# A change to a kernel

A Trainium2 kernel in Tile. Each change is traced through the code before it is run; then its result is given, and at the end why.

## The inputs

From the reference program:

~~~python
D_MODEL = 1024
BATCH = 1
SEQ = 128
DEPTH = 2
DEC_BATCH = 1
DEC_SEQ = 512
PAST_LEN = 128
GRID_W = 64
N_EVEN = (DEPTH + 1) // 2
N_ODD = DEPTH // 2
D_FF = 2816
N_MOD = 9
A_HEADS = 4
A_DK = 128
A_DV = 128
A_W = A_HEADS * A_DK
B_HEADS = 4
B_DK = 64
B_DV = 128
B_QK = B_HEADS * B_DK
B_V = B_HEADS * B_DV
GATE_RANK = 16
GLA_TAU = 16.0
CHUNK = 64
AB_SPLIT = (A_W, A_W, A_W, A_W, A_W, B_QK, B_QK, B_V, B_V, GATE_RANK, GATE_RANK)
AB_IN = sum(AB_SPLIT)
AB_OUT = A_W + B_V
C_HEADS = 16
C_KV_HEADS = 4
C_GROUPS = C_HEADS // C_KV_HEADS
C_HEAD_DIM = 64
C_Q = C_HEADS * C_HEAD_DIM
C_KV = C_KV_HEADS * C_HEAD_DIM
C_SPLIT = (C_Q, C_KV, C_KV)
C_IN = C_Q + 2 * C_KV
WINDOW = 128
BLOCK = 128
ROPE_AXIS_DIM = C_HEAD_DIM // 2
ROPE_FREQS = ROPE_AXIS_DIM // 2
ROPE_BASE = 10000.0
ALPHA = (2.0 * DEPTH) ** 0.25
BETA = (8.0 * DEPTH) ** -0.25
LN_EPS = 1e-5
RMS_EPS = 1e-6
NEG_BIG = -1e30
kernel_name = "hybrid_hgrn2_gla_swa_prefix_dit_step"
~~~

The reference program's inputs, by name, type and shape:

~~~text
x_prompt: float32 [1, 128, 1024]
x_sample: float32 [1, 512, 1024]
state_hgrn: float32 [1, 1, 2, 4, 128, 128]
state_gla: float32 [1, 1, 2, 4, 64, 128]
cache_k: float32 [1, 1, 128, 4, 64]
cache_v: float32 [1, 1, 128, 4, 64]
c: float32 [1, 1024]
c_ctx: float32 [1024]
w_mod: float32 [2, 1024, 9216]
b_mod: float32 [2, 9216]
ln_g: float32 [2, 3, 1024]
ln_b: float32 [2, 3, 1024]
ffn_w1: float32 [2, 2, 1024, 2816]
ffn_w3: float32 [2, 2, 1024, 2816]
ffn_w2: float32 [2, 2, 2816, 1024]
w_in_ab: float32 [1, 1024, 4128]
hgrn_lb: float32 [2, 2, 512]
gla_gate_up: float32 [1, 2, 16, 256]
gla_gate_b: float32 [1, 2, 256]
norm_a: float32 [1, 128]
norm_b: float32 [1, 128]
w_out_ab: float32 [1, 1024, 1024]
w_qkv_c: float32 [1, 1024, 1536]
sink_c: float32 [1, 16]
w_out_c: float32 [1, 1024, 1024]
~~~

## The kernel

This version passes the check below. Parts that the changes do not touch are left out, as marked.

~~~python
import math
from contextlib import ExitStack, nullcontext
import numpy as np
import concourse.bass as bass
import concourse.tile as tile
from concourse import mybir
from concourse._compat import with_exitstack
F32 = mybir.dt.float32
F32R = mybir.dt.float32r
BF16 = mybir.dt.bfloat16
U8 = mybir.dt.uint8
AF = mybir.ActivationFunctionType
ALU = mybir.AluOpType
AX = mybir.AxisListType
P = 128
D = 1024
KT = D // P
NTT = 5
NTOK = NTT * P
FF = 2816
FT = FF // P
# ... lines 22 to 29 stand in the diff
def tile_backbone(ctx, tc, A):
    nc = tc.nc
    PS = bass.MemoryType.PSUM
    const = ctx.enter_context(tc.tile_pool(name="const", bufs=1))
    xp = ctx.enter_context(tc.tile_pool(name="xp", bufs=1))
    hp = ctx.enter_context(tc.tile_pool(name="hp", bufs=1))
    gp = ctx.enter_context(tc.tile_pool(name="gp", bufs=1))
    lnp = ctx.enter_context(tc.tile_pool(name="lnp", bufs=2))
    rawp = ctx.enter_context(tc.tile_pool(name="rawp", bufs=2))
    wp = ctx.enter_context(tc.tile_pool(name="wp", bufs=4))
    sm = ctx.enter_context(tc.tile_pool(name="sm", bufs=4))
    pst = ctx.enter_context(tc.tile_pool(name="pst", bufs=2, space=PS))
    def cload(name, shape, src, dt=F32):
# ... lines 43 to 45 left out
    self32 = lnp.tile([4, 2, P], F32, tag="hf", name="self32")
    nc.sync.dma_start(self32, A["sel"])
    ident = cload("ident", [P, P], A["ident"])
    x = [xp.tile([P, D], F32, name=f"x{t}") for t in range(NTT)]
    sel = const.tile([4, 2, P], F32R, name="sel")
# ... lines 51 to 53 left out
    bmod = cload("bmod", [P, 2, 72], A["bmod"])
    lncol = cload("lncol", [P, 2, 6, KT], A["lncol"])
    modc = [const.tile([P, 2, 72], F32, name=f"modc{l}") for l in range(2)]
# ... lines 57 to 61 left out
    def split(raw, dst, eng=None):
        nc.scalar.copy(dst[:, 0], raw)
        (eng or nc.vector).tensor_tensor(dst[:, 1], raw, dst[:, 0].bitcast(F32), op=ALU.subtract)
    def wunit(src, pool=None, eng=None):
        raw = rawp.tile([P, D], F32, tag="raw", name="raw")
        nc.sync.dma_start(raw, src)
        w = (pool or wp).tile([P, 2, D], F32R, tag="w", name="w")
        split(raw, w, eng)
        return w
    def mm3(out, lhi, llo, rhi, rlo, start, stop, **kw):
        nc.tensor.matmul(out, lhi, rhi, start=start, stop=False, **kw)
        nc.tensor.matmul(out, lhi, rlo, start=False, stop=False, **kw)
        nc.tensor.matmul(out, llo, rhi, start=False, stop=stop, **kw)
    hcur = {}
    def new_h():
        hcur["h"] = hp.tile([P, 2, KT, NTOK], F32R, tag="h", name="h")
    def mod_dot(l, ch, raw, cb, mp):
        for v in range(2):
            j = mp.tile([P, D], BF16, tag="junk", name="junk")
            nc.vector.scalar_tensor_tensor(j, raw, 1.0, cb[v], op0=ALU.mult, op1=ALU.mult,
                                           accum_out=modc[l][:, v, ch:ch + 1])
    def mod_chunk(l, ch, cb, mp):
        raw = lnp.tile([P, D], F32, tag="hf", name="mraw")
        with after_pow():
            nc.sync.dma_start(raw, A["wmod"][l, ch])
        mod_dot(l, ch, raw, cb, mp)
    def mod_part_done(l, part):
# ... lines 89 to 112 stand in the diff
    def affine_cols(i, l, part_shift, part_scale, ln):
        ab = abc[i]
# ... lines 115 to 142 stand in the diff
                    nc.scalar.activation(hf[:, k], ps[:, i], AF.Identity,
                                         bias=ab[:, v, 1, k:k + 1], scale=ab[:, v, 0, k:k + 1])
            qs = slice(q * 4, q * 4 + 4)
            hi = h[:, 0, qs, sl]
            nc.vector.tensor_copy(hi, hf[:, qs])
            nc.vector.tensor_tensor(h[:, 1, qs, sl], hf[:, qs], hi.bitcast(F32), op=ALU.subtract)
    def ln_rows(ln, pool, tag, bufs):
        rows = []
        for i in range(2):
            t = pool.tile([P, D], F32, tag=tag, name="lnbc", bufs=bufs)
            nc.gpsimd.dma_start(t, A["lnrow"][ln, i].unsqueeze(0).to_broadcast([P, D]))
            rows.append(t)
        return rows
    stats = {}
    def half_stats(t, dh):
        if t not in stats:
            stats[t] = sm.tile([P, 2, 6], F32, tag=f"bst{t}", name=f"bst{t}", bufs=1)
        nc.vector.bn_stats(stats[t][:, dh], x[t][:, dh * 512:(dh + 1) * 512])
# ... lines 161 to 173 stand in the diff
        for h in range(2):
            sl = slice(h * 512, h * 512 + 512)
            nc.vector.scalar_tensor_tensor(xt[:, sl], xt[:, sl], mv[:, 0:1], rows[0][:, sl],
                                           op0=ALU.subtract, op1=ALU.mult)
        for h in range(2):
            sl = slice(h * 512, h * 512 + 512)
            if t < 4:
                nc.scalar.activation(xt[:, sl], xt[:, sl], AF.Copy, scale=rs)
                nc.gpsimd.tensor_tensor(xt[:, sl], xt[:, sl], rows[1][:, sl], op=ALU.add)
            else:
                nc.vector.scalar_tensor_tensor(xt[:, sl], xt[:, sl], rs, rows[1][:, sl], op0=ALU.mult, op1=ALU.add)
            nc.sync.dma_start(out[:, sl], xt[:, sl])
    def ln_affine(ln, steps=(0, 1)):
        for i in steps:
            op = (ALU.mult, ALU.add)[i]
            r = lnp.tile([P, D], F32, tag="hf", name="lnbc")
            nc.sync.dma_start(r, A["lnrow"][ln, i].unsqueeze(0).to_broadcast([P, D]))
            for t in range(NTT):
                for h in range(2):
                    sl = slice(h * 512, h * 512 + 512)
                    nc.gpsimd.tensor_tensor(x[t][:, sl], x[t][:, sl], r[:, sl], op=op)
    def fold(t, dh, ps, gate, first, last, eng=None):
        sl = slice(dh * 512, dh * 512 + 512)
        v = 1 if t == 4 else 0
        tmp = sm.tile([P, 512], F32, tag="ftmp", name="ftmp", bufs=2)
        state["dve"] = nc.vector.tensor_tensor(tmp, ps, gate[:, v, sl], op=ALU.mult).ins
        if first:
            nc.vector.scalar_tensor_tensor(x[t][:, sl], x[t][:, sl], ALPHA, tmp, op0=ALU.mult, op1=ALU.add)
        else:
# ... lines 203 to 232 stand in the diff
            for q in range(2):
                ps = psu.tile([P, 512], F32, tag="u", name="cbps")
                nc.tensor.matmul(ps, self32[:, v], crow[:, q * 512:(q + 1) * 512], start=True, stop=True)
# ... lines 236 to 256 stand in the diff
    lb = const.tile([P, 2, 2, 4], F32, name="lb")
    mx = sm.tile([P, 2, 4], F32, tag="lbm", name="lbm")
    nc.vector.tensor_tensor(mx, lbr[:, :, 0], lbr[:, :, 1], op=ALU.max)
    for i in range(2):
        nc.vector.tensor_tensor(lbr[:, :, i], lbr[:, :, i], mx, op=ALU.subtract)
    nc.scalar.activation(lbr, lbr, AF.Exp)
    nc.vector.tensor_tensor(mx, lbr[:, :, 0], lbr[:, :, 1], op=ALU.add)
    nc.vector.reciprocal(mx, mx)
    nc.vector.tensor_tensor(lb[:, 0], lbr[:, :, 0], mx, op=ALU.mult)
    nc.vector.tensor_scalar(lb[:, 1], lb[:, 0], -1.0, 1.0, op0=ALU.mult, op1=ALU.add)
    def ffn(li, gate_spec, fillers, nxt, ln, outs=None):
# ... lines 268 to 274 stand in the diff
            cb = []
            for v in range(2 if fillers and li > 0 else 0):
                t = cp.tile([P, D], F32, tag="cb", name="cb", bufs=2)
                with after_pow():
# ... lines 279 to 300 stand in the diff
                return w
            def temp(tag="m"):
                return et.tile([P, HALF], F32, tag=tag, name=tag, bufs=4 if tag == "m" else 2)
            def combos():
                sub, plus = ALU.subtract, ALU.add
                for k in range(4):
                    r = lambda name, part: R[name][:, part, k].bitcast(F32)
                    def terms(eng, a, *rest):
                        dst = temp()
                        for op, b in rest:
                            ins = eng.tensor_tensor(dst, a, b, op=op).ins
                            a = dst
                        return dst, ins
                    def fin(name, raw, eng):
                        hi = R[name][:, 0, k]
                        nc.scalar.copy(hi, raw)
                        eng.tensor_tensor(R[name][:, 1, k], raw, hi.bitcast(F32), op=sub)
                    t1, _ = terms(nc.vector, r("T1", 0), (sub, r("B11", 0)), (sub, r("B11", 1)), (plus, r("T1", 1)))
                    t3, ins = terms(nc.gpsimd, r("B22", 0), (sub, r("T1", 0)), (plus, r("B22", 1)), (sub, r("T1", 1)))
                    t2, _ = terms(nc.vector, r("B22", 0), (sub, t1), (plus, r("B22", 1)))
                    t4, _ = terms(nc.vector, r("B21", 0), (sub, t2), (plus, r("B21", 1)))
                    fin("T2", t2, nc.vector)
                    fin("T3", t3, nc.gpsimd)
                    fin("T4", t4, nc.vector)
                    fin("T1", t1, nc.vector)
                return ins
            def gsplit(gt, v, fi, j):
                sl = slice(j * HALF, (j + 1) * HALF)
# ... lines 329 to 354 stand in the diff
                X, Y, Z = {}, {}, {}
                def comb(dst, a, b, op):
                    (nc.vector if lead and li > 0 else nc.gpsimd).tensor_tensor(dst, a, b, op=op)
                def prods(banks, w, name, start):
                    for m in range(2):
                        if start:
                            banks[m] = psu.tile([P, 512], F32, tag="u", name="aps")
                        r = R[name]
                        for k in range(4):
                            o = m * 512 + k * P
                            mm3(banks[m][:, :HALF], w[:, 0, o:o + P], w[:, 1, o:o + P], r[:, 0, k], r[:, 1, k],
                                start and k == 0, k == 3, skip_group_check=True)
                def add(dst, a, b, op=ALU.add):
# ... lines 368 to 374 stand in the diff
                def m5_done():
                    for m in range(2):
                        add(wv[m], m1[m], Z[m][:, :HALF])
                def c11():
                    v = temp("s")
                    nc.scalar.activation(v, X[0][:, :HALF], AF.Silu)
                    hidden(v, X[1][:, :HALF], 0, 0)
                def m6_done():
                    for m in range(2):
                        add(u2[m], Y[m][:, :HALF], m1[m])
                def summed(v, banks, i, j):
# ... lines 386 to 412 left out
                if not lead:
                    s4 = wsplit(r12)
                    prods(X, a12, "B21", False)
                    c11()
                    a22 = wsplit(r22)
                    prods(Y, s2, "T2", True)
                    m6_done()
                else:
                    a22 = wsplit(r22)
                prods(Y, s3, "T3", False)
                summed(wv, Y, 1, 1)
                prods(Z, s4, "B22", False)
# ... lines 425 to 497 stand in the diff
            for ch in range(8):
                def f(cb, cp, l=l, p=p, ch=ch):
                    mod_chunk(l, p * 8 + ch, cb, cp)
                    if ch == 7:
                        mod_part_done(l, p)
                fl.append(f)
        return fl
    def out_proj(src, ots, gate, first, psp, tag, last=False, ab=None, tiles=range(NTT)):
        us = {kt: wunit(src[kt]) for kt in ots}
        for t in tiles:
            sl = slice(t * P, (t + 1) * P)
            for dh in range(2):
                ps = psp.tile([P, 512], F32, tag=tag, name="ops")
# ... lines 511 to 517 stand in the diff
        h = hcur["h"]
        for g in groups:
            sl = slice(g * HALF, (g + 1) * HALF)
            ps = psp.tile([P, 512], F32, tag=tag, name="pps")
            for k in range(KT):
                mm3(ps[:, :HALF], w[:, 0, k * P:(k + 1) * P], w[:, 1, k * P:(k + 1) * P],
                    h[:, 0, k, sl], h[:, 1, k, sl], k == 0, k == KT - 1)
            evac(ps[:, :HALF], g * HALF, HALF)
    def proj_tm(ws, psp, tag, evac, tiles=range(NTT)):
        h = hcur["h"]
# ... lines 528 to 535 left out
    def mixer_ab(nxt, ln):
        with ExitStack() as c2:
            ep = c2.enter_context(tc.tile_pool(name="mep", bufs=1))
            c1 = c2.enter_context(tc.tile_pool(name="mc1", bufs=1))
            tp = c2.enter_context(tc.tile_pool(name="mtp", bufs=1))
# ... lines 541 to 556 left out
                    mf = lnp.tile([P, 512], F32, tag="hf", name="mf")
# ... lines 558 to 566 left out
            def scan_unit(q, k, la, d, scale):
                if d == 0:
                    nc.vector.tensor_tensor_scan(la, rsm[:, 0:NTOK], la, 0.0, op0=ALU.mult, op1=ALU.add)
                    last = 63
                else:
                    nc.vector.tensor_tensor_scan(la[:, ::-1], rsm[:, 1:NTOK + 1][:, ::-1], la[:, ::-1], 0.0,
                                                 op0=ALU.mult, op1=ALU.add)
                    last = 0
# ... lines 575 to 596 left out
            def intra(units, r0, rn, v, h, t0, n):
                for d in range(2):
                    qd, ki = units[d][0], units[d][1]
                    ps = psc.tile([P, 4, P], F32, tag="c", name="atps")
                    for i in range(n):
                        sl = slice((t0 + i) * P, (t0 + i + 1) * P)
# ... lines 603 to 781 left out
            def C(u, sample):
                t0, n, order = (0, 4, samp) if sample else (4, 1, prom)
                heads = heads_of(u)
                outs = [intra(un[u], r0, rn, v, h, t0, n) for (r0, rn, h, v) in heads]
                for d in range(2):
                    chain(order[d], d, st0[u][:, d] if sample else None, heads, un[u][d], outs, t0,
                          None if sample else saver(u))
                opened[u, sample] = outs
            def F(u, sample):
                pi = u // 2 if u < 4 else u - 2
                t0, n = (0, 4) if sample else (4, 1)
                if pi not in ots:
                    ots[pi] = {}
                    tags = ("f", "k", "f", "k") if pi == 3 else ("ot",) * 4
                    for h in range(2):
                        ots[pi][2 * pi + h] = [tp.tile([P, NTOK], F32R, tag=tags[2 * h + i], name="ot",
                                                       bufs=2 if pi == 3 else 4) for i in range(2)]
                for (r0, rn, h, v), o in zip(heads_of(u), opened.pop((u, sample))):
                    finish(o, t0, n, h, sgl[pi], *ots[pi][2 * pi + h])
            def DD(pi):
                out_proj(A["wout_ab"], ots[pi], keep["gate"], pi == 0, psp, "p")
            def CF(u, sample):
                C(u, sample)
                F(u, sample)
            PA(0)
            keep["gate"] = gate_tile(0, 5, False)
# ... lines 808 to 825 left out
            C(3, True)
            V(2)
            F(3, True)
            CF(3, False)
            PB(0)
            DD(1)
            C(4, True)
            SG(2)
            F(4, True)
# ... lines 835 to 845 stand in the diff
    def mixer_c(nxt, ln):
        with ExitStack() as c2:
            c1 = c2.enter_context(tc.tile_pool(name="cc1", bufs=1))
            tp = c2.enter_context(tc.tile_pool(name="ctp", bufs=1))
            psu = c2.enter_context(tc.tile_pool(name="psu", bufs=6, space=PS))
            tab = c1.tile([P, 2, 4, 64], F32, name="tab")
            nc.gpsimd.dma_start(tab, A["rope"])
# ... lines 853 to 864 left out
            def rope(dst, ps, t):
                cos = tab[:, 0, t:t + 1].to_broadcast([P, 4, 64])
                nc.vector.tensor_tensor(dst, ps, cos, op=ALU.mult)
                tmp = tp.tile([P, 4, 64], F32, tag="rt", name="rt", bufs=2)
                s5 = ps.rearrange("p h (a z f) -> p h a z f", a=2, z=2)
                d5 = tmp.rearrange("p h (a z f) -> p h a z f", a=2, z=2)
                sn = tab[:, 1, t].rearrange("p (a z f) -> p a z f", a=2, z=2)
                for z in range(2):
                    nc.vector.tensor_tensor(d5[:, :, :, z], s5[:, :, :, 1 - z],
                                            sn[:, :, z].unsqueeze(1).to_broadcast([P, 4, 2, 16]), op=ALU.mult)
                nc.vector.tensor_tensor(dst, dst, tmp, op=ALU.add)
            def keys(kr, pos):
# ... lines 877 to 883 stand in the diff
                    for i in range(4):
                        nc.tensor.transpose(ps[:, i], ks[:, q * 2 + i // 2, i % 2].bitcast(F32), ident)
                    nc.scalar.copy(kS[:, q * 2:q * 2 + 2, :, pos],
                                   ps.rearrange("p (a b) e -> p a b e", a=2))
            kc = tp.tile([P, 4, 64], F32, tag="kr", name="kc", bufs=2)
            nc.gpsimd.dma_start(kc, A["cache_k"])
            keys(kc, POS["c"])
            nc.gpsimd.dma_start(vt[:, 5], A["cache_v"].rearrange("p h e -> p (h e)"))
            def k_evac(ps, t):
                kr = tp.tile([P, 4, 64], F32, tag="kr", name="kr", bufs=2)
                pv = ps.rearrange("p (h e) -> p h e", h=4)
                if t < 4:
                    rope(kr, pv, t)
                    keys(kr, POS[t])
                else:
                    nc.scalar.copy(kr, pv)
                    nc.gpsimd.dma_start(A["new_k"], kr)
                    keys(kr, POS["p"])
            def v_evac(ps, t):
                nc.scalar.copy(vt[:, t], ps)
# ... lines 904 to 910 stand in the diff
            keep = {}
            wq, wo, qSs, prs, ots, qsts = {}, {}, {}, {}, {}, {}
            def stage_a(u):
                j, t = divmod(u, NTT)
                if t == 0:
                    wq[j] = [wunit(A["wqkv"][4 + j * 2 + i]) for i in range(2)]
                o = t * P
                ps = psu.tile([P, 512], F32, tag="u", name="qps")
                for k in range(KT):
# ... lines 920 to 940 left out
            def stage_b(u, e):
# ... lines 942 to 954 left out
                banks = []
# ... lines 956 to 973 left out
                nm = sm.tile([P, 2], F32, tag="nm", name="nm")
# ... lines 975 to 979 left out
                for i in range(2):
                    nc.scalar.activation(pr[:, i, :W], banks[i][:, :W], AF.Exp, scale=0.125,
                                         bias=nm[:, i:i + 1], accum_out=rsum[:, i:i + 1])
# ... lines 983 to 986 left out
            def stage_c(u):
# ... lines 988 to 1006 left out
                src = po[:, :256].rearrange("p (a b) -> p a b", a=2)
# ... lines 1008 to 1011 left out
            def stage_d(u):
                j, t = divmod(u, NTT)
                if t == 0:
                    wo[j] = [wunit(A["wout_c"][2 * j + i]) for i in range(2)]
                    if j == 3:
                        keep["ab"] = affine_cols(*nxt)
                        new_h()
                ot = ots.pop(u)
                for dh in range(2):
                    ps = psu.tile([P, 512], F32, tag="u", name="ops")
# ... lines 1022 to 1028 stand in the diff
            for s in range(-3, NU + 2):
                if s == -1:
                    ln_affine(ln - 1)
                    keep["gate"] = gate_tile(1, 5, False)
                if s + 3 < NU:
                    stage_a(s + 3)
                if 0 <= s + 1 < NU:
# ... lines 1036 to 1046 left out
    outs = [A["y_sample"][t * P:(t + 1) * P, :] for t in range(4)] + [A["y_prompt"]]
# ... lines 1048 to 1052 left out
    ffn(3, (1, 8), [], None, 5, outs)
_OUTS = [("y_prompt", (128, 1024)), ("y_sample", (512, 1024)), ("new_hgrn", (2, 4, 128, 128)),
         ("new_gla", (2, 4, 64, 128)), ("new_k", (128, 4, 64)), ("new_v", (128, 4, 64))]
def _layout(i):
    f = lambda a: np.ascontiguousarray(a, dtype=np.float32)
    a = {}
    a["x"] = f(np.concatenate([i["x_sample"][0], i["x_prompt"][0]], 0))
    a["cvec"] = f(np.stack([i["c"][0], i["c_ctx"]]))
# ... lines 1061 to 1067 stand in the diff
    a["lnrow"] = f(ln.transpose(1, 0, 2))
    a["lncol"] = f(ln.reshape(2, 6, KT, P).transpose(3, 0, 1, 2))
    w13 = np.stack([i["ffn_w1"].reshape(4, D, FF), i["ffn_w3"].reshape(4, D, FF)], 1)
    w13 = w13.reshape(4, 2, 2, 4, P, FT // 2, 2, P)
    a["w13"] = f(w13.transpose(0, 5, 6, 2, 4, 1, 3, 7).reshape(4, FT // 2, 2, 2, P, D))
    w2 = i["ffn_w2"].reshape(4, FT // 2, 2, P, 2, 512)
    a["w2"] = f(w2.transpose(0, 1, 4, 3, 2, 5).reshape(4, FT // 2, 2, P, D))
    w = i["w_in_ab"][0]
    def fm(c0, n=P):
        u = np.zeros((D, P), np.float32)
# ... lines 1078 to 1130 left out
def kernel(**inputs):
# ... lines 1132 to 1135 left out
    A = {}
    for name, arr in _layout({k: np.asarray(v) for k, v in inputs.items()}).items():
        arrays[f"in_{name}"] = arr
        A[name] = nc.dram_tensor(f"in_{name}", arr.shape, mybir.dt.from_np(arr.dtype), kind="ExternalInput").ap()
    for name, shape in _OUTS:
        A[name] = nc.dram_tensor(f"out_{name}", shape, F32, kind="ExternalOutput").ap()
# ... lines 1142 to 1148 left out
~~~

## The check

Each version is built for the chip and then run in the instruction-level simulator with its race detector on. The run must end, and the outputs must be finite and agree with the reference within bounds. A version can fail by a data race, a semaphore race, a deadlock, NaN or inf, wrong values, a read of memory that it has not written, or a refusal by the build. The simulator fills memory that was never written with NaN and refuses most reads of bytes that still belong to an earlier tile. Tile gives a tile its slot at its first write; tiles of one tag take their slots in the order in which the code first writes them, while other ready work may be reordered; a deadlock over slots is found when the kernel is built.

## Change 1, to the kernel above

~~~diff
--- before.py
+++ after.py
@@ -22,8 +22,8 @@
 ALPHA = 4.0 ** 0.25
 LN_EPS = 1e-5
 RMS_EPS = 1e-6
-FPARTS = (2, 1, 2, 2, 2, 2)
-PLAIN = (3, 1, 1, 1)
+DOWN = {1: (0, 1), 3: (2,), 4: (3, 4), 6: (5, 6), 8: (7, 8), 10: (9, 10)}
+PLAIN = (2, 1, 1, 1)
 HALF = NTOK // 2
 NCH = NTOK // 64
 @with_exitstack
@@ -89,24 +89,26 @@
         sl = slice(part * 8, part * 8 + 8)
         for v in range(2):
             nc.vector.tensor_tensor(modc[l][:, v, sl], modc[l][:, v, sl], bmod[:, l, sl], op=ALU.add)
-    def gate_tile(l, part, half):
+    def gate_tile(l, part, half, pool=None):
         g = gp.tile([P, 2, D], F32, tag="gate", name="gate")
         gs = sm.tile([P, 8, 2, 2], F32R, tag="gs", name="gs", bufs=1)
         for v in range(2):
             col = modc[l][:, v, part * 8:part * 8 + 8]
             nc.scalar.copy(gs[:, :, v, 0], col)
             nc.vector.tensor_tensor(gs[:, :, v, 1], col, gs[:, :, v, 0].bitcast(F32), op=ALU.subtract)
-        row = lnp.tile([4, 2, 512], F32R, tag="hf", name="grow")
         for q in range(2):
+            if pool is None:
+                row = lnp.tile([4, 512], F32R, tag="hf", name="grow")
+            else:
+                row = pool.tile([4, 512], F32R, tag="junk", name="grow")
             pt = pst.tile([4, 512], F32, tag="t", name="gpt")
             for i in range(4):
                 nc.tensor.transpose(pt[:, i * P:(i + 1) * P],
                                     gs[:, q * 4 + i].rearrange("p a b -> p (a b)").bitcast(F32), ident)
-            nc.scalar.copy(row[:, q], pt)
-        for v in range(2):
-            for q in range(2):
+            nc.scalar.copy(row, pt)
+            for v in range(2):
                 ps = pst.tile([P, 512], F32, tag="t", name="gps")
-                nc.tensor.matmul(ps, sel[:, v], row[:, q], start=True, stop=True)
+                nc.tensor.matmul(ps, sel[:, v], row, start=True, stop=True)
                 nc.scalar.activation(g[:, v, q * 512:(q + 1) * 512], ps, AF.Copy, scale=0.5 if half else 1.0)
         return g
     abc = [const.tile([P, 2, 2, KT], F32, name=f"abc{i}") for i in range(2)]
@@ -115,28 +117,24 @@
         for v in range(2):
             s = modc[l][:, v, part_scale * 8:part_scale * 8 + 8]
             sh = modc[l][:, v, part_shift * 8:part_shift * 8 + 8]
-            if ln is None:
-                nc.vector.tensor_scalar(ab[:, v, 0], s, 1.0, None, op0=ALU.add)
-                nc.vector.tensor_copy(ab[:, v, 1], sh)
-            else:
-                gcol, bcol = lncol[:, 0, ln], lncol[:, 1, ln]
-                nc.vector.scalar_tensor_tensor(ab[:, v, 0], s, 1.0, gcol, op0=ALU.add, op1=ALU.mult)
-                nc.vector.scalar_tensor_tensor(ab[:, v, 1], s, 1.0, bcol, op0=ALU.add, op1=ALU.mult)
-                nc.vector.tensor_tensor(ab[:, v, 1], ab[:, v, 1], sh, op=ALU.add)
+            gcol, bcol = lncol[:, 0, ln], lncol[:, 1, ln]
+            nc.vector.scalar_tensor_tensor(ab[:, v, 0], s, 1.0, gcol, op0=ALU.add, op1=ALU.mult)
+            nc.vector.scalar_tensor_tensor(ab[:, v, 1], s, 1.0, bcol, op0=ALU.add, op1=ALU.mult)
+            nc.vector.tensor_tensor(ab[:, v, 1], ab[:, v, 1], sh, op=ALU.add)
         return ab
-    def to_hidden(t, src, ab, both=False):
+    def to_hidden(t, src, ab, quarters=(0, 1), both=False):
         v = 1 if t == 4 else 0
         h = hcur["h"]
         sl = slice(t * P, (t + 1) * P)
         hf = lnp.tile([P, KT, P], F32, tag="hf", name="hf")
-        for q in range(2):
+        for q in quarters:
             ps = pst.tile([P, 4, P], F32, tag="t", name="trps")
             for i in range(4):
                 k = q * 4 + i
                 nc.tensor.transpose(ps[:, i], src[:, k * P:(k + 1) * P], ident)
             for i in range(4):
                 k = q * 4 + i
-                if both and q == 1:
+                if both and i % 2 == 1:
                     nc.vector.tensor_scalar(hf[:, k], ps[:, i], ab[:, v, 0, k:k + 1], ab[:, v, 1, k:k + 1],
                                             op0=ALU.mult, op1=ALU.add)
                 else:
@@ -161,13 +159,27 @@
     def layer_norm(t, ab, rows=None, out=None, hidden=True):
         xt = x[t]
         mv = sm.tile([P, 2], F32, tag="mv", name="mv")
-        nc.vector.bn_aggr(mv, stats.pop(t))
         ve = sm.tile([P, 1], F32, tag="ve", name="ve")
-        nc.vector.tensor_scalar(ve, mv[:, 1:2], LN_EPS, None, op0=ALU.add)
+        if t in stats:
+            nc.vector.bn_aggr(mv, stats.pop(t))
+            nc.vector.tensor_scalar(ve, mv[:, 1:2], LN_EPS, None, op0=ALU.add)
+        else:
+            nm = sm.tile([P, 1], F32, tag="nmr", name="nmr")
+            j = rows[2].tile([P, D], BF16, tag="junk", name="junk")
+            nc.scalar.activation(j, xt, AF.Copy, accum_out=mv[:, 0:1])
+            nc.vector.tensor_scalar(nm, mv[:, 0:1], -1.0 / D, None, op0=ALU.mult)
+            nc.vector.tensor_scalar(mv[:, 0:1], mv[:, 0:1], 1.0 / D, None, op0=ALU.mult)
+            j = rows[2].tile([P, D], BF16, tag="junk", name="junk")
+            nc.scalar.activation(j, xt, AF.Square, bias=nm, accum_out=mv[:, 1:2])
+            nc.vector.tensor_scalar(ve, mv[:, 1:2], 1.0 / D, LN_EPS, op0=ALU.mult, op1=ALU.add)
         rs = sm.tile([P, 1], F32, tag="rs", name="rs")
         pow_mhalf(rs, ve, 1)
         if out is None:
-            nc.vector.tensor_scalar(xt, xt, mv[:, 0:1], rs, op0=ALU.subtract, op1=ALU.mult)
+            nm = sm.tile([P, 1], F32, tag="nmr", name="nmr")
+            nc.vector.tensor_scalar(nm, mv[:, 0:1], rs, -1.0, op0=ALU.mult, op1=ALU.mult)
+            for h in range(2):
+                sl = slice(h * 512, h * 512 + 512)
+                nc.scalar.activation(xt[:, sl], xt[:, sl], AF.Identity, bias=nm, scale=rs)
             if hidden:
                 to_hidden(t, xt, ab)
             return
@@ -203,30 +215,23 @@
             (eng or nc.vector).tensor_tensor(x[t][:, sl], x[t][:, sl], tmp, op=ALU.add)
         if last:
             half_stats(t, dh)
-    def start_mod(cp, tq, psu):
+    def start(cp, tq, psu, raws):
         crow = lnp.tile([4, D], F32, tag="hf", name="crow")
         nc.sync.dma_start(crow, A["crow"])
         cc = sm.tile([P, KT, 2], F32, tag="cc", name="cc", bufs=1)
         nc.scalar.dma_start(cc, A["ccol"])
-        shift, scale = [], []
-        def load(dst, src, i, t):
-            v = t.rearrange("p a b -> p (a b)")[:, 0:2 * D].bitcast(F32).rearrange("p (a b) -> p a b", a=2)
-            nc.sync.dma_start(v, src[2 * i:2 * i + 2].rearrange("a p d -> p a d"))
-            dst.append(v)
-        wm = A["wmod"][0, 8:16]
-        wt = lambda pool: pool.tile([P, 2, D], F32R, tag="w", name="wst")
         st = tq.tile([P, 6 * 4 * HALF], F32R, tag="t", name="tst")
-        stv = [st[:, i * 2 * D:(i + 1) * 2 * D].rearrange("p (a b) -> p a b", a=2) for i in range(3)]
-        load(scale, wm, 0, wt(wp))
-        load(shift, A["wshift"], 0, wt(wp))
-        load(scale, wm, 1, wt(wp))
-        load(scale, wm, 2, wt(wp))
-        load(shift, A["wshift"], 1, stv[0])
-        load(scale, wm, 3, gp.tile([P, 2, D], F32, tag="gate", name="wst"))
-        load(shift, A["wshift"], 2, stv[1])
-        load(shift, A["wshift"], 3, stv[2])
-        for t in range(NTT):
-            nc.sync.dma_start(x[t], A["x"][t * P:(t + 1) * P, :])
+        flat = [wp.tile([P, 2, D], F32R, tag="w", name="wst").rearrange("p a b -> p (a b)") for _ in range(4)]
+        flat += [st[:, i * 2 * D:(i + 1) * 2 * D] for i in range(3)]
+        flat.append(gp.tile([P, 2, D], F32, tag="gate", name="wst").rearrange("p a b -> p (a b)"))
+        stage = [f.bitcast(F32).rearrange("p (a b) -> p a b", a=2) for f in flat]
+        for q in range(2):
+            for i in range(4):
+                nc.sync.dma_start(stage[q * 4 + i], A["wstart"][q, 2 * i:2 * i + 2].rearrange("a p d -> p a d"))
+            if q == 0:
+                for t in range(NTT):
+                    nc.sync.dma_start(x[t], A["x"][t * P:(t + 1) * P, :])
+            raws(q)
         cb = []
         for v in range(2):
             t = cp.tile([P, D], F32, tag="cb", name="cb", bufs=2)
@@ -236,21 +241,27 @@
                 nc.scalar.activation(t[:, q * 512:(q + 1) * 512], ps, AF.Silu)
             cb.append(t)
         nc.scalar.activation(cc, cc, AF.Silu)
-        ps = [psu.tile([P, 512], F32, tag="u", name="mps") for _ in range(2)]
-        for k in range(KT):
-            for q in range(2):
-                nc.tensor.matmul(ps[q][0:2], cc[:, k], shift[k // 2][:, k % 2, q * 512:(q + 1) * 512],
-                                 start=k == 0, stop=k == KT - 1)
-            mod_dot(0, 8 + k, scale[k // 2][:, k % 2], cb, cp)
-        row = lnp.tile([2, D], F32, tag="hf", name="mrow")
+        new_h()
+        ab = abc[0]
         for q in range(2):
-            nc.scalar.copy(row[:, q * 512:(q + 1) * 512], ps[q][0:2])
-        pt = pst.tile([P, KT, 2], F32, tag="t", name="mpt")
-        for k in range(KT):
-            nc.tensor.transpose(pt[:, k], row[:, k * P:(k + 1) * P], ident[0:2, 0:2])
-        for v in range(2):
-            nc.vector.tensor_tensor(modc[0][:, v, 0:8], pt[:, :, v], bmod[:, 0, 0:8], op=ALU.add)
-        mod_part_done(0, 1)
+            ps = [psu.tile([P, 512], F32, tag="u", name="mps") for _ in range(2)]
+            for k in range(KT):
+                for i in range(2):
+                    nc.tensor.matmul(ps[i][0:2], cc[:, k], stage[q * 4 + k // 2][:, k % 2, i * 512:(i + 1) * 512],
+                                     start=k == 0, stop=k == KT - 1)
+            row = lnp.tile([2, D], F32, tag="hf", name="mrow")
+            for i in range(2):
+                nc.scalar.copy(row[:, i * 512:(i + 1) * 512], ps[i][0:2])
+            pt = pst.tile([P, KT, 2], F32, tag="t", name="mpt")
+            for k in range(KT):
+                nc.tensor.transpose(pt[:, k], row[:, k * P:(k + 1) * P], ident[0:2, 0:2])
+            ks = slice(q * 4, q * 4 + 4)
+            for v in range(2):
+                nc.vector.tensor_tensor(ab[:, v, 1, ks], pt[:, 0:4, v], bmod[:, 0, ks], op=ALU.add)
+                nc.vector.scalar_tensor_tensor(ab[:, v, 0, ks], pt[:, 4:8, v], 1.0, bmod[:, 0, 8 + q * 4:12 + q * 4],
+                                               op0=ALU.add, op1=ALU.add)
+            for t in range(NTT):
+                to_hidden(t, x[t], ab, (q,), True)
         return cb
     lbr = const.tile([P, 2, 2, 4], F32, name="lbr")
     nc.gpsimd.dma_start(lbr, A["hgrn_lb"])
@@ -268,7 +279,7 @@
         with ExitStack() as c2:
             rawp2 = c2.enter_context(tc.tile_pool(name="rawp2", bufs=2))
             tq = c2.enter_context(tc.tile_pool(name="tq", bufs=1))
-            gq = c2.enter_context(tc.tile_pool(name="gq", bufs=1))
+            gq = c2.enter_context(tc.tile_pool(name="gq", bufs=2))
             et = c2.enter_context(tc.tile_pool(name="et", bufs=1))
             cp = c2.enter_context(tc.tile_pool(name="cp", bufs=1))
             psu = c2.enter_context(tc.tile_pool(name="psu", bufs=6, space=PS))
@@ -279,22 +290,22 @@
                     nc.gpsimd.dma_start(t, A["cvec"][v].unsqueeze(0).to_broadcast([P, D]))
                 nc.scalar.activation(t, t, AF.Silu)
                 cb.append(t)
-            if li == 0:
-                cb = start_mod(cp, tq, psu)
-                ab = affine_cols(0, 0, 0, 1, None)
-                new_h()
-                for t in range(NTT):
-                    to_hidden(t, x[t], ab, True)
-            h = hcur["h"]
-            tt = tq.tile([P, 6 * 4 * HALF], F32R, tag="t", name="tt").rearrange("p (j a k n) -> p j a k n", j=3, a=2, k=4)
-            R = {"B11": h[:, :, 0:4, 0:HALF], "B21": h[:, :, 4:8, 0:HALF], "B22": h[:, :, 4:8, HALF:],
-                 "T1": h[:, :, 0:4, HALF:], "T2": tt[:, 0], "T3": tt[:, 1], "T4": tt[:, 2]}
             count = {"raw": 0}
+            first = {}
             def rawtile(src):
                 count["raw"] += 1
                 t = (rawp2 if count["raw"] % 4 < 2 else rawp).tile([P, D], F32, tag="raw", name="raw")
                 nc.sync.dma_start(t, src)
                 return t
+            def first_raws(j):
+                for i in range(2):
+                    first[i, j] = rawtile(A["w13"][li, 0, i, j])
+            if li == 0:
+                cb = start(cp, tq, psu, first_raws)
+            h = hcur["h"]
+            tt = tq.tile([P, 6 * 4 * HALF], F32R, tag="t", name="tt").rearrange("p (j a k n) -> p j a k n", j=3, a=2, k=4)
+            R = {"B11": h[:, :, 0:4, 0:HALF], "B21": h[:, :, 4:8, 0:HALF], "B22": h[:, :, 4:8, HALF:],
+                 "T1": h[:, :, 0:4, HALF:], "T2": tt[:, 0], "T3": tt[:, 1], "T4": tt[:, 2]}
             def wsplit(raw):
                 w = wp.tile([P, 2, D], F32R, tag="w", name="w")
                 split(raw, w)
@@ -329,26 +340,34 @@
                 hi = gt[:, 0, fi, sl]
                 nc.scalar.copy(hi, v)
                 state["dve"] = nc.vector.tensor_tensor(gt[:, 1, fi, sl], v, hi.bitcast(F32), op=ALU.subtract).ins
-            def plain(p, gt, s):
-                src = A["w13"][li, p]
-                ws = [[wsplit(rawtile(src[i, j])) for j in range(2)] for i in range(2)]
-                for g in range(2):
-                    sl = slice(g * HALF, (g + 1) * HALF)
+            def plain(p, gt):
+                ws = {}
+                for j in range(2):
                     for i in range(2):
-                        pp = []
-                        for m in range(2):
-                            ps = psu.tile([P, 512], F32, tag="u", name="aps")
-                            for k in range(KT):
-                                w = ws[i][k // 4]
-                                o = m * 512 + (k % 4) * P
-                                mm3(ps[:, :HALF], w[:, 0, o:o + P], w[:, 1, o:o + P], h[:, 0, k, sl], h[:, 1, k, sl],
-                                    k == 0, k == KT - 1)
-                            pp.append(ps)
-                        v = temp("s")
-                        nc.scalar.activation(v, pp[0][:, :HALF], AF.Silu)
-                        nc.vector.tensor_tensor(v, v, pp[1][:, :HALF], op=ALU.mult)
-                        gsplit(gt, v, 2 * s + i, g)
-            def pair(p, gt, s, lead):
+                        ws[i, j] = wsplit(first[i, j] if (p, li) == (0, 0) else rawtile(A["w13"][li, p, i, j]))
+                banks = {}
+                def part(g, i, j):
+                    w = ws[i, j]
+                    for m in range(2):
+                        if j == 0:
+                            banks[g, i, m] = psu.tile([P, 512], F32, tag="u", name="aps")
+                        for k in range(4):
+                            o = m * 512 + k * P
+                            r = h[:, :, 4 * j + k, g * HALF:(g + 1) * HALF]
+                            mm3(banks[g, i, m][:, :HALF], w[:, 0, o:o + P], w[:, 1, o:o + P], r[:, 0], r[:, 1],
+                                j + k == 0, j == 1 and k == 3)
+                order = [(g, i) for g in range(2) for i in range(2)]
+                early = 3 if (p, li) == (0, 0) else 0
+                for g, i in order[:early]:
+                    part(g, i, 0)
+                for n, (g, i) in enumerate(order):
+                    for j in range(1 if n < early else 0, 2):
+                        part(g, i, j)
+                    v = temp("s")
+                    nc.scalar.activation(v, banks[g, i, 0][:, :HALF], AF.Silu)
+                    nc.vector.tensor_tensor(v, v, banks[g, i, 1][:, :HALF], op=ALU.mult)
+                    gsplit(gt, v, i, g)
+            def pair(p, gt, lead):
                 src = A["w13"][li, p]
                 r11, r21, r22, r12 = (rawtile(src[i, j]) for i, j in ((0, 0), (1, 0), (1, 1), (0, 1)))
                 m1, wv, u2 = ([temp(tag) for m in range(2)] for tag in ("m", "v", "u"))
@@ -368,7 +387,7 @@
                     nc.vector.tensor_tensor(dst, a, b, op=op)
                 def hidden(a, b, i, j):
                     add(a, a, b, ALU.mult)
-                    gsplit(gt, a, 2 * s + i, j)
+                    gsplit(gt, a, i, j)
                 def m1_done():
                     for m in range(2):
                         nc.scalar.copy(m1[m], X[m][:, :HALF])
@@ -425,73 +444,77 @@
                 summed(u2, Z, 0, 1)
                 prods(Y, a22, "T4", False)
                 summed(m1, Y, 1, 0)
-            p0 = 0
             todo = list(fillers)
             ntodo = len(todo)
+            NP = FT // 2
             def run_fillers(n):
                 share = n / (NP - 2) if li == 0 else (n - 2) / (NP - 4)
                 with tc.issue_after(state["dve"]):
-                    while todo and ntodo - len(todo) < ntodo * share:
+                    while todo and ntodo - len(todo) < max(ntodo * share, 8 if li == 0 else 0):
                         todo.pop(0)(cb, cp)
-            gate = None
-            rows = None
-            ab_next = None
-            NP = FT // 2
-            for pi, np_ in enumerate(FPARTS):
-                gt = gq.tile([P, 2, 2 * max(FPARTS), NTOK], F32R, tag="g", name="g")
-                for s in range(np_):
-                    if p0 + s < PLAIN[li]:
-                        plain(p0 + s, gt, s)
-                        if p0 + s == 0 and li > 0:
-                            gate = gate_tile(*gate_spec, True)
-                    else:
-                        lead = p0 + s == PLAIN[li]
-                        if lead:
-                            t3_done = combos()
-                            if li > 0:
-                                with tc.issue_after(t3_done):
-                                    ln_affine(ln - 1)
-                        pair(p0 + s, gt, s, lead)
-                    run_fillers(p0 + s + 1)
-                if pi == 0 and li == 0:
-                    gate = gate_tile(*gate_spec, True)
-                last = pi == len(FPARTS) - 1
-                if last and li == 0:
-                    tc.keep_in_program_order(nc.scalar.preload_act_table_set("natural_log_exp_and_others"))
+            def down(pairs, gs):
+                last = pairs[-1] == NP - 1
+                n = len(pairs)
+                rows = ab_next = None
                 if last:
+                    if li == 0:
+                        tc.keep_in_program_order(nc.scalar.preload_act_table_set("natural_log_exp_and_others"))
                     run_fillers(NP)
                     if outs is not None:
-                        rows = ln_rows(ln, cp, "cb", 2)
+                        rows = ln_rows(ln, cp, "cb", 2) + [cp]
                     if nxt is not None:
                         ab_next = affine_cols(*nxt)
                         new_h()
-                us = [[wsplit(rawtile(A["w2"][li, p0 + u, dh])) for u in range(np_)] for dh in range(2)]
+                us = [[wsplit(rawtile(A["w2"][li, p, dh])) for p in pairs] for dh in range(2)]
                 banks = {}
-                def down(t, dh, s):
+                def part(t, dh, s):
                     if s == 0:
                         banks[t, dh] = psu.tile([P, 512], F32, tag="u", name="bps")
-                    w = us[dh][s]
+                    w, g = us[dh][s], gs[s]
                     for i in range(2):
                         o = i * 512
-                        fi = 2 * s + i
-                        mm3(banks[t, dh], gt[:, 0, fi, t * P:(t + 1) * P], gt[:, 1, fi, t * P:(t + 1) * P],
-                            w[:, 0, o:o + 512], w[:, 1, o:o + 512], fi == 0, fi == 2 * np_ - 1)
+                        mm3(banks[t, dh], g[:, 0, i, t * P:(t + 1) * P], g[:, 1, i, t * P:(t + 1) * P],
+                            w[:, 0, o:o + 512], w[:, 1, o:o + 512], s + i == 0, s == n - 1 and i == 1)
                 if last:
                     order = [(t, dh) for t in range(NTT) for dh in range(2)]
                 else:
                     order = [(t, dh) for dh in range(2) for t in range(NTT)]
-                early = 0 if np_ == 1 else 2 if last else 4
+                early = 0 if n == 1 else 2 if last else 4
                 for t, dh in order[:early]:
-                    down(t, dh, 0)
+                    part(t, dh, 0)
+                if not gates:
+                    gates.append(gate_tile(*gate_spec, True, cp))
                 for i, (t, dh) in enumerate(order):
-                    for s in range(1 if i < early else 0, np_):
-                        down(t, dh, s)
-                    fold(t, dh, banks[t, dh], gate, pi == 0, last, None if last and dh == 1 else nc.gpsimd)
+                    for s in range(1 if i < early else 0, n):
+                        part(t, dh, s)
+                    pool = dh == 0 if last else n > 1 or i % 2 == 0
+                    fold(t, dh, banks[t, dh], gates[0], pairs[0] == 0, last and (outs is None or t == 4), nc.gpsimd if pool else None)
                     if last and dh == 1:
                         layer_norm(t, ab_next, rows, None if outs is None else outs[t])
                     if i == NTT - 1:
-                        run_fillers(p0 + np_ + 0.5)
-                p0 += np_
+                        run_fillers(pairs[-1] + 1.5)
+            gts = {}
+            gates = []
+            for p in range(NP):
+                gts[p] = gt = gq.tile([P, 2, 2, NTOK], F32R, tag="g", name="g")
+                if p < PLAIN[li]:
+                    plain(p, gt)
+                    if p == 0 and li > 0:
+                        gates.append(gate_tile(*gate_spec, True, cp))
+                else:
+                    lead = p == PLAIN[li]
+                    if lead:
+                        t3_done = combos()
+                        if li > 0:
+                            with tc.issue_after(t3_done):
+                                ln_affine(ln - 1)
+                    pair(p, gt, lead)
+                if p != 1:
+                    run_fillers(p + 1.1)
+                if p in DOWN:
+                    down(DOWN[p], [gts[i] for i in DOWN[p]])
+                if p == 1:
+                    run_fillers(p + 1.1)
     def mods(l, parts):
         fl = []
         for p in parts:
@@ -511,7 +534,7 @@
                 for i, (kt, (hi, lo)) in enumerate(ots.items()):
                     mm3(ps, hi[:, sl], lo[:, sl], us[kt][:, 0, dh * 512:dh * 512 + 512],
                         us[kt][:, 1, dh * 512:dh * 512 + 512], i == 0, i == len(ots) - 1)
-                fold(t, dh, ps, gate, first, last)
+                fold(t, dh, ps, gate, first, last, nc.gpsimd if last and dh == 0 else None)
             if last:
                 layer_norm(t, ab)
     def proj_fm(w, psp, tag, evac, groups=(0, 1)):
@@ -835,11 +858,10 @@
             CF(4, False)
             PB(1)
             V(3)
-            C(5, False)
+            C(5, True)
             SG(3)
-            F(5, False)
-            C(5, True)
             F(5, True)
+            CF(5, False)
             ab = affine_cols(*nxt)
             new_h()
             out_proj(A["wout_ab"], {**ots[2], **ots[3]}, keep["gate"], False, psp, "p", True, ab, (0, 1, 2, 3, 4))
@@ -877,7 +899,7 @@
                 ks = tp.tile([P, 4, 2, P], F32R, tag="pr", name="kst", bufs=2)
                 nc.scalar.copy(ks[:, :, 0, 0:64], kr)
                 nc.scalar.copy(ks[:, :, 1, 64:128], kr)
-                nc.gpsimd.tensor_tensor(ks[:, :, 0, 64:128], kr, ks[:, :, 0, 0:64].bitcast(F32), op=ALU.subtract)
+                nc.vector.tensor_tensor(ks[:, :, 0, 64:128], kr, ks[:, :, 0, 0:64].bitcast(F32), op=ALU.subtract)
                 nc.scalar.copy(ks[:, :, 1, 0:64], ks[:, :, 0, 64:128].bitcast(F32))
                 for q in range(2):
                     ps = pst.tile([P, 4, P], F32, tag="t", name="ktp")
@@ -904,7 +926,7 @@
                 if t == 4:
                     nc.gpsimd.dma_start(A["new_v"].rearrange("p h e -> p (h e)"), vt[:, 4])
             for i, ev in ((0, k_evac), (1, v_evac)):
-                ws = [wunit(A["wqkv"][i * 2 + u], None, nc.gpsimd) for u in range(2)]
+                ws = [wunit(A["wqkv"][i * 2 + u]) for u in range(2)]
                 proj_tm(ws, psu, "u", ev)
             blocks = {0: [0, 1, "c"], 1: [0, 1, 2, "c"], 2: [1, 2, "c", 3], 3: [2, "c", 3], 4: ["p"]}
             hold = hcur["h"]
@@ -1022,7 +1044,7 @@
                     for i in range(2):
                         mm3(ps, ot[:, 0, i], ot[:, 1, i], wo[j][i][:, 0, dh * 512:dh * 512 + 512],
                             wo[j][i][:, 1, dh * 512:dh * 512 + 512], i == 0, i == 1)
-                    fold(t, dh, ps, keep["gate"], j == 0, j == 3, nc.gpsimd if j < 3 else None)
+                    fold(t, dh, ps, keep["gate"], j == 0, j == 3, nc.gpsimd if j < 3 or dh == 0 else None)
                 if j == 3:
                     layer_norm(t, keep["ab"], hidden=False)
             NU = 4 * NTT
@@ -1061,7 +1083,7 @@
     a["crow"] = np.zeros((4, D), np.float32)
     a["crow"][0::2] = a["cvec"]
     a["ccol"] = f(a["cvec"].reshape(2, KT, P).transpose(2, 1, 0))
-    a["wshift"] = f(i["w_mod"][0, :, 0:D].reshape(KT, P, D))
+    a["wstart"] = f(i["w_mod"][0, :, 0:2 * D].reshape(KT, P, 2, 2, 512).transpose(3, 0, 1, 2, 4).reshape(2, KT, P, D))
     a["wmod"] = f(i["w_mod"].transpose(0, 2, 1).reshape(2, 72, P, D))
     a["bmod"] = f(i["b_mod"].reshape(2, 72, P).transpose(2, 0, 1))
     ln = np.stack([i["ln_g"].reshape(6, D), i["ln_b"].reshape(6, D)])
~~~

### Trace

1. Hunks in order.
- Constants: `FPARTS` becomes `DOWN`; `PLAIN[0]` goes from 3 to 2.
- `gate_tile`: one row `[4, 512]` per q, from `lnp` "hf" or from `cp` "junk".
- `affine_cols`: loses its `ln is None` arm. `to_hidden`: gains `quarters`, and `both` now alternates engines by `i % 2`.
- `layer_norm`: a ScalarE statistics branch, tag "nmr", and normalising on ScalarE when `out is None`.
- `start_mod` becomes `start`: `wstart` staging, shift and scale by matmul in two halves, writing `abc[0]`.
- `ffn`: `gq` bufs 2, `first_raws`, a reordered `plain`, `pair` without `s`, `down` and the main loop rewritten.
- `out_proj` and `stage_d`: the add for dh 0 goes to GpSimd.
- `mixer_ab`: the order of C/F(5). `mixer_c`: `keys` and `wunit` use VectorE.
- `_layout`: `wshift` becomes `wstart`.

2. DOWN and gq slots. Each `gt` is 2·2·640·4 = 10240 B; two make 20480 B, equal to the old single `[P,2,4,NTOK]` tile. First trips: gt0 and gt1 fill both slots and `down((0,1))` reads them at p=1. Then gt2 and gt3. At p=3 only (2,) is consumed, so gt3 stays live. Does gt4 find a slot? `down((2,))` stands before gt4's first write, so gt2's slot is free, and `down((3,4))` follows. p=5,6 and 7,8 follow the same pattern; the last call takes 9 and 10. All eleven pairs are consumed once: `DOWN` values cover 0 to 10. No cycle.

3. gate timing in ffn 0. `if not gates` builds the gate inside `down` at p=1. Is its modulation ready? `if p != 1: run_fillers(p + 1.1)` runs at p=0 with `max(ntodo * share, 8 ...)`, so at least eight chunks go, and at `ch == 7` `mod_part_done` adds the bias. That the first part listed is the gate's rests on the calls in 1048-1052, left out. The old code also made this gate after pair 1, with `ntodo*2/9` chunks run. Later ffns build the gate after `plain(0)`, as before. `run_fillers(NP)` gives share 11/9 or 9/7, so all fillers end before `affine_cols(*nxt)`.

4. gate_tile rows. `row` is `[4,512]` F32R, 2048 B, equal to the BF16 `[P,1024]` junk, so tag "junk" does not grow. It is written by `nc.scalar.copy(row, pt)` and read by two matmuls with `sel[:, v]` (K=4, N=512, one bank). pst has two slots: pt is released by the copy, each gps by its activation. q=1's row waits for q=0's two matmuls, which come earlier in the code. Closed.

5. start, staging. flat[0..3] are the four "w" slots, flat[4..6] lie in `st` (3·2048 = 6144 of 7680 elements), flat[7] in "gate". Each view is `[P,2,D]` in F32, and the DMA source `wstart[q, 2i:2i+2]` rearranges to the same shape. All eight pairs are written before the matmuls. lnp "hf" holds self32 and crow until the cb matmuls end; only then does mrow need a slot. No wait runs backwards.

6. start, arithmetic. `wstart`: (1024, 2048) → (KT,P,2,2,512) → transpose(3,0,1,2,4) gives (q,KT,P,s,512), so a row is shift half then scale half. The matmul with i=0 gives shift, i=1 scale, over `stage[q*4 + k//2][:, k%2]`: k=0 → stage 0 row 0; k=7, q=1 → stage 7 row 1. Transposes k=0..3 are shift, 4..7 scale. `ab[:, v, 1, ks]` takes bmod columns 0..3 or 4..7; `ab[:, v, 0, ks]` takes 8..11 or 12..15 plus 1.0. This is the removed arm's formula. Each DVE instruction has one PSUM input, as the Trainium skill's PSUM page allows. modc[0] parts 0 and 1 now go unwritten; the printed readers use modc only through affine_cols, gate_tile and mod_part_done, some of whose part numbers sit in calls left out.

7. to_hidden. With quarters `(q,)` hf is half written, but the reads are `hf[:, qs]` only. With `both`, ScalarE and VectorE now read one bank `ps` alternately. Can they collide? The Trainium skill's PSUM page says two engines on one bank and quadrant raise an error, reads included. Both accesses are to the same tensor `ps`, and Tile serialises any same-bank pair of two engines within a tensor. So this costs time only. Printed callers pass `(q,), True` or nothing; the layer_norm(hidden=False) counterpart is in left-out lines.

8. plain. first_raws counts 1,2 (j=0) and 3,4 (j=1): pools rawp2, rawp, rawp, rawp2, two in each of two bufs. The dictionary keys `first[i, j]` match the reads `first[i, j]` at (p, li) == (0, 0). Four w tiles fill four slots. early=3 opens three groups of two banks: six psu banks, the whole pool. n=0 then runs j=1, and silu and mult free two banks; n=3 (g=1, i=1) opens two after that. start is `j + k == 0` and stop `j == 1 and k == 3`, each group in its own bank, so one group's first_mm cannot clear another's bits. Weight offset `m*512 + k*P` and h index `4*j + k` equal the former `k//4`, `k%4` split. Part j=0 reads only h k 0..3.

9. pair, combos. With PLAIN[0]=2 the lead is p=2, so combos overwrites T1 after plain 0 and 1 have read it, a WAR on the same tile h that Tile orders. `gsplit(gt, a, i, j)` stays within fi 0..1.

10. down. `us` holds 4 or 2 w tiles; early 4, 2 or 0 banks of 6; the gate uses pst. fi maps to `g[:, :, i]`, start `s + i == 0`, stop at s=n-1, i=1. `first` is `pairs[0] == 0`. A fold on GpSimd adds `x` and `tmp`, both SBUF; the PSUM read stays on VectorE.

11. layer_norm. Who leaves stats absent? Only ffn 3, t<4, because of `outs is None or t == 4`; there rows has three entries, `+ [cp]`. Sum → nm = -sum/D and mv0 = sum/D; Square with bias nm sums to D·var; `1.0/D` plus LN_EPS gives ve, matching bn_aggr. The later code reads mv[:, 0:1] as the mean. Earlier stats are popped at each layer_norm, so no stale entry selects the wrong branch. Does the accumulator start from unwritten mv? The skill's ScalarE tables page says it adds the results along the free dim; the softmax's `rsum` uses the same output, its setup left out. The out-None path: nm = mean·rs·(-1), then x·rs + nm, correct algebra; scale and bias are [P,1] pointers.

12. mixer_ab. C(5,True), SG(3), F(5,True), CF(5,False) is the order of u=4. ots[3] was formerly first written in F(5,False) ahead of C(5,True)'s reads; now one C still follows it, the other one. Both C's take `un[5]`; their tiles lie in left-out lines. Both F's still run before out_proj.

13. mixer_c. `ks` and `kr` start at partition 0, so the VectorE operands share a quadrant. SBUF growth is "nmr" alone, a few small columns.

14. Weighing. No printed line shows a fault. The riskiest new access is the alternating two-engine read of one bank in to_hidden, closed by Tile's same-bank ordering within the tensor. Residual risk sits in the left-out callers, the ots[3] slots and the ScalarE accumulator use. The forecast is a pass.

Verdict before the run: it passes the check (chance of passing: 85 in 100).

### Result

The version passed the check.

## Why change 1 passed

A near version read memory that it had not written, or went out of bounds:

~~~text
RuntimeError: Attempt to read data for sbuf tensor modc0_99 (id: 17) accessed memory that's partially uninitialized
~~~

From that version to this one:

~~~diff
--- before.py
+++ after.py
@@ -451,5 +451,5 @@
                 share = n / (NP - 2) if li == 0 else (n - 2) / (NP - 4)
                 with tc.issue_after(state["dve"]):
-                    while todo and ntodo - len(todo) < ntodo * share:
+                    while todo and ntodo - len(todo) < max(ntodo * share, 8 if li == 0 else 0):
                         todo.pop(0)(cb, cp)
             def down(pairs, gs):
~~~

The easiest place to break is the first gate of `ffn(0)`. `down((0, 1))` runs at `p == 1` and builds it, but the filler call for that trip now follows `down`. So only the call at `p == 0`, `run_fillers(p + 1.1)`, comes before the gate. There the share is 1.1/9, about 0.122 of `ntodo`. Each part has eight chunks, and `mod_part_done` follows `ch == 7`. A list of 57 or fewer chunks would yield at most seven by share alone; the list's length is not printed.

`max(ntodo * share, 8 if li == 0 else 0)` forces eight. The near version differs by that line alone, and its message names `modc0` as partially uninitialized. The reader is likely `nc.scalar.copy(gs[:, :, v, 0], col)` in `gate_tile`, which takes eight columns; the message does not name it. A write that stands later in the code gives the read nothing to wait for.

The earlier kernel was protected by making the gate after `run_fillers(2)`, with share 2/9. The deciding rule, that unwritten memory may as a rule not be read, comes from the check and the message; the need for eight chunks comes from the code.

On a chip. No chip run of this version is shown, and a pass in the simulator leaves that open.

The trace in hindsight. The forecast was right. Step 3 decided it: the gate comes at `p == 1`, and "at least eight chunks go" at `p == 0`. It quoted the `max` but did not work out that 1.1/9 of `ntodo` alone could fall short, the fault that the near version shows. No step that the forecast rests on is false, but two say too much. Step 4's wait of the q=1 row on q=0's matmuls holds for the single-buffered `cp` row, not for `lnp`, which has two slots. Step 13's growth by "nmr" alone overlooks `ffn(3)`, which has no fillers and now also takes a "junk" tile from `cp`. Step 3 rested on left-out calls for which part the fillers list first; step 12 left the `ots[3]` and `un[5]` tiles open, step 11 the accumulator, and step 6 the part numbers. The passing run settles these for the simulator.

To carry over. When a consumer moves ahead of a quota of deferred producers, count how many producers the quota has run by then, and compare that with the full set of columns the consumer reads.
